# A change to a kernel

A Trainium2 kernel in Tile. Each change is traced through the code before it is run; then its result is given, and at the end why.

## The inputs

From the reference program:

~~~python
D_MODEL = 1024
BATCH = 1
SEQ = 4096
DEPTH = 1
DEC_BATCH = 1
DEC_SEQ = 1024
PAST_LEN = 128
N_MEM = 256
HEAD_DIM = 64
D_HY = 384
N_ATT_HEADS = 6
D_ATT = N_ATT_HEADS * HEAD_DIM
N_MEM_HEADS = 4
D_MEM = N_MEM_HEADS * HEAD_DIM
D_MIX = D_HY + D_ATT + D_MEM
D_IN = 3 * D_HY + 3 * D_ATT + D_MEM + D_MIX
FILTER_BANDS = 16
FILTER_EMB = 1 + 2 * FILTER_BANDS
FILTER_HIDDEN = 64
DECAY_TARGET = 1e-2
FAST_DECAY_PCT = 0.3
SLOW_DECAY_PCT = 1.5
DILATED_CONFIGS = ((128, 1), (512, 4), (2048, 16))
N_BUCKETS = 32
MAX_DISTANCE = 1024
RMS_EPS = 1e-6
NEG_INF = -1e30
kernel_name = 'hymba_hyena_dilated_memxattn_encoder'
_drawn_inputs = setup_inputs
def setup_inputs(seed: int = 0) -> dict:
    key = jax.random.key(seed)
    ks = jax.random.split(key, 24)
    f32 = jnp.float32
    nrm = lambda k, shape, s: jax.random.normal(k, shape, f32) * s
    gain = lambda k, shape: 1.0 + 0.02 * jax.random.normal(k, shape, f32)
    return {
        'x_prompt': jax.random.normal(ks[0], (BATCH, SEQ, D_MODEL), f32),
        'x_sample': jax.random.normal(ks[1], (DEC_BATCH, DEC_SEQ, D_MODEL), f32),
        'mem_prompt': jax.random.normal(ks[2], (BATCH, N_MEM, D_MODEL), f32),
        'mem_sample': jax.random.normal(ks[3], (DEC_BATCH, N_MEM, D_MODEL), f32),
        'norm_in': gain(ks[4], (DEPTH, D_MODEL)),
        'w_in': nrm(ks[5], (DEPTH, D_MODEL, D_IN), D_MODEL ** -0.5),
        'hy_conv_w': nrm(ks[6], (DEPTH, 3, 3 * D_HY), 3 ** -0.5),
        'hy_conv_b': nrm(ks[7], (DEPTH, 3 * D_HY), 0.02),
        'hy_filt_w1': nrm(ks[8], (DEPTH, FILTER_EMB, FILTER_HIDDEN), FILTER_EMB ** -0.5),
        'hy_filt_b1': nrm(ks[9], (DEPTH, FILTER_HIDDEN), 0.02),
        'hy_filt_freq': gain(ks[10], (DEPTH, FILTER_HIDDEN)),
        'hy_filt_w2': nrm(ks[11], (DEPTH, FILTER_HIDDEN, FILTER_HIDDEN), FILTER_HIDDEN ** -0.5),
        'hy_filt_b2': nrm(ks[12], (DEPTH, FILTER_HIDDEN), 0.02),
        'hy_filt_w3': nrm(ks[13], (DEPTH, FILTER_HIDDEN, 2 * D_HY), FILTER_HIDDEN ** -0.5),
        'hy_skip': nrm(ks[14], (DEPTH, D_HY), 1.0),
        'att_q_norm': gain(ks[15], (DEPTH, HEAD_DIM)),
        'att_k_norm': gain(ks[16], (DEPTH, HEAD_DIM)),
        'mem_norm': gain(ks[17], (DEPTH, D_MODEL)),
        'w_mem_kv': nrm(ks[18], (DEPTH, D_MODEL, 2 * D_MEM), D_MODEL ** -0.5),
        'mem_q_norm': gain(ks[19], (DEPTH, HEAD_DIM)),
        'mem_k_norm': gain(ks[20], (DEPTH, HEAD_DIM)),
        'w_out': nrm(ks[21], (DEPTH, D_MIX, D_MODEL), D_MIX ** -0.5),
        'rel_bias': nrm(ks[22], (N_BUCKETS, N_ATT_HEADS), 0.1),
    }
def setup_inputs(seed=0):
    import zlib
    import numpy as np
    out = dict(_drawn_inputs(seed))
    spreads = {}
    factors = {'norm_in': 3.165,
     'hy_conv_b': 3.739,
     'hy_filt_b1': 4.713,
     'hy_filt_freq': 6.913,
     'hy_filt_b2': 4.14,
     'att_q_norm': 49.01,
     'att_k_norm': 38.614,
     'mem_norm': 21.779,
     'mem_q_norm': 22.235,
     'mem_k_norm': 22.53,
     'rel_bias': 64.0}
    for name, (base, spread) in spreads.items():
        noise = np.random.default_rng([zlib.crc32(name.encode()), seed]).standard_normal(out[name].shape)
        drawn = base * np.exp(spread * noise) if base else spread * noise
        out[name] = __import__('jax').numpy.asarray(drawn.astype(out[name].dtype))
    for name, factor in factors.items():
        out[name] = (out[name] * factor).astype(out[name].dtype)
    return out
~~~

## The kernel

This version passes the check below. Parts that the changes do not touch are left out, as marked.

~~~python
import math
from contextlib import ExitStack
import numpy as np
import concourse.bass as bass
import concourse.tile as tile
from concourse import mybir
from concourse._compat import with_exitstack
from concourse.bass_isa import ReduceOp
from concourse.masks import make_identity
F32 = mybir.dt.float32
F32R = mybir.dt.float32r
F16 = mybir.dt.float16
I32 = mybir.dt.int32
AF = mybir.ActivationFunctionType
ALU = mybir.AluOpType
AX = mybir.AxisListType
PSUM = bass.MemoryType.PSUM
DRAM = bass.MemoryType.DRAM
P = 128
DM = 1024
KC = DM // P
DH = 384
H = 6
HM = 4
E = 64
NMEM = 256
EPS = 1e-6
NEG = -1e30
CONFIGS = ((128, 1), (512, 4), (2048, 16))
C_QH, C_QL, C_MQ, C_K = 0, 768, 1152, 1664
ROW = C_K + 768
E1 = E + 1
VH = H * E1
VW = VH + DH
YW = VH + H
N1 = 128
TWO_PI = 2.0 * math.pi
MAGIC = 12582912.0
def _split16(a):
    a = np.asarray(a, np.float64)
    hi = a.astype(np.float16)
    lo = (a - hi.astype(np.float64)).astype(np.float16)
    return hi, lo
def shape_constants(L):
    f32 = np.float32
    N = 2 * L
    NB = N // N1
# ... lines 48 to 59 left out
    def w_of(k1):
        ph = -TWO_PI * ((np.outer(n2, k2) / NB) % 1.0 + ((n2[:, None] * k1) % N) / N)
        return np.cos(ph), np.sin(ph)
    def real_of(k1):
        wr, wi = w_of(k1)
        return np.block([[wr, wi], [-wi, wr]]), np.block([[wr.T, -wi.T], [wi.T, wr.T]]) * 0.5
    q = P // (2 * NB)
    G = -(-K1 // q)
# ... lines 68 to 94 left out
def common_constants():
# ... lines 96 to 108 left out
    c["delta"] = np.ascontiguousarray(np.tile(np.abs(lin)[None, :], (P, 1)))
# ... lines 110 to 120 left out
    c["mask"] = np.tile(np.where(np.abs(rel) <= 64, 0.0, NEG).astype(np.float32)[None], (H, 1))
# ... lines 122 to 124 left out
IDLE_F, K_F, C_FFN = 50000, 2.6, 1800
K_C, IDLE_1, IDLE_2, IDLE_3, IDLE_M = 1.35, (34000, 28000), (9000, 16000), 18000, 60000
K_A, IDLE_A, GATE_IDLE = 0.77, 35000, 0
LAG_I, WS_BUFS = 7, 6
MIX, K_Q = 0.3, 0.77
AHEAD = 2
GP = 6000000
PREP_AT = 0, 2, 4, 6
def weave(tc, *streams):
    live = [[g, 0.0, p] for g, p in streams]
    while live:
        s = min(live, key=lambda v: v[1])
        tc.cur_priority = s[2]
        try:
            s[1] += next(s[0])
        except StopIteration:
            live.remove(s)
        s[2] = tc.cur_priority
def scaled(gen, k):
    for cost in gen:
        yield cost * (k() if callable(k) else k)
def pipe(n, *stages):
    for t in range(n + max(lag for lag, _ in stages)):
        for lag, stage in stages:
            if 0 <= t - lag < n:
                yield from stage(t - lag)
class Layer:
    def __init__(self, ctx, tc, x, out, seqs):
        self.tc, self.nc = tc, tc.nc
        self.x, self.out, self.seqs = x, out, seqs
        self.const = ctx.enter_context(tc.tile_pool(name="const", bufs=1))
        self.dram = ctx.enter_context(tc.tile_pool(name="dram", bufs=1, space=DRAM))
        self.hts, self.rows, self.vrows = {}, {}, {}
        self.yc, self.ym, self.gt = {}, {}, {}
        self.s_d, self.x0_d, self.as_d, self.bs, self.cv = {}, {}, {}, {}, {}
        self.kmT, self.vm, self.rn = {}, {}, {}
    def ld(self, out, in_):
        self.nc.sync.dma_start(out=out, in_=in_)
    def st(self, out, in_):
        self.nc.sync.dma_start(out=out, in_=in_)
    def rsqrt(self, pool, v, n, tag):
        nc = self.nc
        y = pool.tile([P, n], F32, tag=tag + "y", name="rs_y")
        t = pool.tile([P, n], F32, tag=tag + "t", name="rs_t")
        nc.vector.reciprocal(t, v)
        nc.scalar.activation(out=y, in_=t, func=AF.Sqrt)
        nc.vector.tensor_tensor(out=t, in0=y, in1=y, op=ALU.mult)
        nc.vector.scalar_tensor_tensor(out=t, in0=t, scalar=-0.5, in1=v, op0=ALU.mult, op1=ALU.mult)
        nc.vector.scalar_tensor_tensor(out=y, in0=t, scalar=1.5, in1=y, op0=ALU.add, op1=ALU.mult)
        return y
    def pow2(self, out, m):
        self.nc.vector.tensor_single_scalar(
            out=out.bitcast(I32), in_=m.bitcast(I32), scalar=0x7F800000, op=ALU.bitwise_and
        )
    def wsplit(self, pool, parts, S, gain=None, tag="ws", bufs=3):
        nc = self.nc
        n = len(parts)
        ws = []
        a = pool.tile([P, 4, 4], F32, tag=tag + "a", name="wsa", bufs=2)
        for j, (src, _, _) in enumerate(parts):
            w = pool.tile([P, KC, P], F32, tag=tag, name="ws", bufs=bufs)
            self.ld(w, src)
            if gain is not None:
                nc.gpsimd.tensor_tensor(out=w, in0=w, in1=gain.unsqueeze(2).to_broadcast([P, KC, P]), op=ALU.mult)
            nc.vector.tensor_reduce(
                out=a[:, 0, j:j + 1], in_=w, axis=AX.XY, op=ALU.max, apply_absolute_value=True
            )
            ws.append(w)
        nc.gpsimd.partition_all_reduce(a[:, 1, :n], a[:, 0, :n], P, ReduceOp.max)
        nc.vector.tensor_scalar_max(a[:, 1, :n], a[:, 1, :n], 1e-30)
        self.pow2(a[:, 2, :n], a[:, 1, :n])
        nc.vector.tensor_scalar_mul(S, a[:, 2, :n], 1.0 / 16.0)
        nc.vector.reciprocal(a[:, 3, :n], S)
        for j, (_, dhi, dlo) in enumerate(parts):
            w = ws[j]
            nc.scalar.activation(out=dhi, in_=w, func=AF.Identity, scale=a[:, 3, j:j + 1])
            for k in range(0, KC, 4):
                nc.vector.scalar_tensor_tensor(
                    out=dlo[:, k:k + 4], in0=w[:, k:k + 4], scalar=a[:, 3, j:j + 1], in1=dhi[:, k:k + 4],
                    op0=ALU.mult, op1=ALU.subtract,
                )
    def wparts(self, src, cols, dst):
        return [
            (src[:, c:c + P].rearrange("(k p) n -> p k n", p=P), dst[:, :, 0, d * P:(d + 1) * P],
             dst[:, :, 1, d * P:(d + 1) * P])
            for d, c in cols
        ]
    def mm3(self, out, lh, ll, rh, rl, n, pick_l, pick_r, cols=512):
        nc = self.nc
        for k in range(n):
            nc.tensor.matmul(out, pick_l(lh, k), pick_r(rh, k), start=(k == 0), stop=False)
            nc.tensor.matmul(out, pick_l(lh, k), pick_r(rl, k), start=False, stop=False)
            nc.tensor.matmul(out, pick_l(ll, k), pick_r(rh, k), start=False, stop=(k == n - 1))
            yield 3 * 0.425 * cols
    def setup(self):
        nc, c, x = self.nc, self.const, self.x
        self.ident = c.tile([P, P], F32, name="ident")
        make_identity(nc, self.ident)
        self.ident16 = c.tile([P, P], F16, name="ident16")
        nc.vector.tensor_copy(self.ident16, self.ident)
        self.ones = c.tile([P, P], F32, name="ones")
        nc.vector.memset(self.ones, 1.0)
        self.g_in = c.tile([P, KC], F32, name="g_in")
        self.ld(self.g_in, x["norm_in"][0].rearrange("(k p) -> p k", p=P))
        self.cinv = {}
        for i, (off, L) in enumerate(self.seqs):
            self.kmT[i] = c.tile([P, 2 * HM, NMEM], F16, name=f"kmT{i}")
            self.vm[i] = c.tile([P, 2, HM * E1 + HM * E], F16, name=f"vm{i}")
            self.rows[i] = self.dram.tile([L, ROW], F16, name=f"rows{i}")
            self.vrows[i] = self.dram.tile([L, VW], F16, name=f"vrows{i}")
            self.s_d[i] = self.dram.tile([3, P, L], F32, name=f"s_d{i}")
            self.x0_d[i] = self.dram.tile([3, P, L], F32, name=f"x0_d{i}")
            self.cv[i] = self.dram.tile([3, P, L], F32, name=f"cv{i}")
            NB = 2 * L // N1
            G = -(-65 // (P // (2 * NB)))
            self.as_d[i] = self.dram.tile([P, NB, 768], F16, name=f"as_d{i}")
            self.as_d[i, "k"] = self.dram.tile([P, NB, 768], F16, name=f"as_k{i}")
            self.bs[i] = self.dram.tile([P, G, 768], F16, name=f"bs{i}")
            self.yc[i] = [self.dram.tile([L, YW], F32, name=f"yc{i}_{j}") for j in range(3)]
            self.ym[i] = self.dram.tile([L, 256], F32, name=f"ym{i}")
            self.gt[i] = [self.dram.tile([P, KC, 512], F32, name=f"gt{i}_{b}") for b in range(L // 512)]
            for b in range(L // 512):
                self.hts[i, b] = self.dram.tile([P, 4, 16, P], F16, name=f"hts{i}_{b}")
    def setup_late(self):
        nc, c, x = self.nc, self.const, self.x
        self.g_mem = c.tile([P, KC], F32, name="g_mem")
        self.ld(self.g_mem, x["mem_norm"][0].rearrange("(k p) -> p k", p=P))
        self.S_v = c.tile([P, H], F32, name="S_v")
        self.S_mem = c.tile([P, 4], F32, name="S_mem")
        gains = c.tile([P, 4, E], F32, name="gains")
        for i, nm in enumerate(("att_q_norm", "att_k_norm", "mem_q_norm", "mem_k_norm")):
            self.ld(gains[:, i], x[nm][0].partition_broadcast(P))
        self.gk = c.tile([P, 2, E], F32, name="gk")
        nc.vector.tensor_tensor(out=self.gk, in0=gains[:, 0:4:2], in1=gains[:, 1:4:2], op=ALU.mult)
        a = c.tile([P, 2, 4], F32, name="gsc")
        for i in range(2):
            nc.vector.tensor_reduce(
                out=a[:, i, 0:1], in_=self.gk[:, i], axis=AX.X, op=ALU.max, apply_absolute_value=True
            )
        nc.vector.tensor_scalar_max(a[:, :, 0:1], a[:, :, 0:1], 1e-30)
        self.pow2(a[:, :, 1:2], a[:, :, 0:1])
        nc.vector.reciprocal(a[:, :, 2:3], a[:, :, 1:2])
        for i in range(2):
            nc.vector.tensor_scalar_mul(self.gk[:, i], self.gk[:, i], a[:, i, 2:3])
        self.lsc = c.tile([P, 2, 3], F32, name="lsc")
        nc.vector.tensor_scalar_mul(self.lsc[:, :, 0:1], a[:, :, 1:2], E ** -0.5)
        nc.vector.tensor_scalar_mul(self.lsc[:, :, 1:2], a[:, :, 2:3], E ** 0.5)
        nc.vector.tensor_scalar_mul(self.lsc[:, :, 2:3], a[:, :, 1:2], -(E ** -0.5))
        self.dft = c.tile([P, 4, P], F16, name="dft")
        self.ld(self.dft, x["dft"].rearrange("p (a b) -> p a b", a=4))
        for i in range(len(self.seqs)):
            self.cinv[i] = c.tile([P, 2, 64], F16, name=f"cinv{i}")
            self.ld(self.cinv[i], x[f"cinv{i}"].rearrange("p (a b) -> p a b", a=2))
    def norm_rows(self, pool, srcs, batch):
        nc = self.nc
        xts = []
        for src in srcs:
            xts.append(pool.tile([P, DM], F32, tag="xt", name="xt", bufs=4))
            self.ld(xts[-1], src)
        for t0 in range(0, len(srcs), batch):
            v = pool.tile([P, batch], F32, tag=f"nv{batch}", name="nv", bufs=2)
            xns = []
            for t in range(batch):
                xn = pool.tile([P, DM], F32, tag="xn", name="xn", bufs=4)
                nc.scalar.activation(out=xn, in_=xts[t0 + t], func=AF.Square, accum_out=v[:, t:t + 1])
                xns.append(xn.bitcast(F16))
            nc.vector.tensor_scalar(out=v, in0=v, scalar1=1.0 / DM, scalar2=EPS, op0=ALU.mult, op1=ALU.add)
            r = self.rsqrt(pool, v, batch, f"n{batch}")
            for t, xn in enumerate(xns):
                xt = xts[t0 + t]
                nc.scalar.activation(out=xn[:, :DM], in_=xt, func=AF.Identity, scale=r[:, t:t + 1])
                nc.vector.scalar_tensor_tensor(
                    out=xn[:, DM:], in0=xt, scalar=r[:, t:t + 1], in1=xn[:, :DM], op0=ALU.mult, op1=ALU.subtract
                )
                yield xn
    def prep_block(self, pool, i, b, hT, batch):
        srcs = [self.x[f"x{i}"][t * P:(t + 1) * P, :] for t in range(4 * b, 4 * b + 4)]
        for t, xn in enumerate(self.norm_rows(pool, srcs, batch)):
            self.nc.sync.dma_start_transpose(out=hT[:, t], in_=xn)
            if t == 3:
                self.st(self.hts[i, b], hT)
            yield
    def qkv_weights(self, pool, wpool):
        nc = self.nc
        self.hA = [pool.tile([P, 16, P], F16, tag=f"r{j}", name=f"hA{j}", bufs=1) for j in range(3)]
        self.wA = [
            pool.tile([P, KC, 2, w], F16, tag=f"w{j}", name=f"wA{j}", bufs=1) for j, w in enumerate((512, 512, 384))
        ]
        self.mem23 = pool
        win = self.x["w_in"][0]
        src_cols = (
            [1152 + P * j for j in range(3)] + [2304 + P * j for j in range(2)]
            + [1536 + P * j for j in range(3)] + [1920 + P * j for j in range(3)]
        )
        S = self.const.tile([P, 11], F32, name="S_w")
        self.S2 = self.const.tile([P, 16], F32, name="S2")
        self.Sr = Sr = self.const.tile([P, 16], F32, name="Sr")
        for js, wA in zip(((0, 1, 2, 3), (4, 5, 6, 7), (8, 9, 10)), self.wA):
            parts = self.wparts(win, [(d, src_cols[j]) for d, j in enumerate(js)], wA)
            self.wsplit(wpool, parts, S[:, js[0]:js[-1] + 1], self.g_in, bufs=4)
            for j in js:
                dst = Sr[:, 2 * j:2 * j + 2] if j < 8 else self.S_v[:, 2 * j - 16:2 * j - 14]
                nc.vector.tensor_copy(dst, S[:, j:j + 1].to_broadcast([P, 2]))
        nc.vector.scalar_tensor_tensor(out=self.S2, in0=Sr, scalar=1.0 / E, in1=Sr, op0=ALU.mult, op1=ALU.mult)
    def qkv(self, pool, ps, extra):
        nc = self.nc
        S2, Sr = self.S2, self.Sr
        tiles = [(i, b) for i, (off, L) in enumerate(self.seqs) for b in range(L // P)]
        starts = (0, 512, 1024)
        zss, hs = {}, {}
        def load(n):
            i, b = tiles[n]
            hs[n] = self.hA[n % 3]
            self.ld(hs[n], self.hts[i, b // 4][:, b % 4])
        def products(n, gi):
            c0, wA = starts[gi], self.wA[gi]
            w, h = wA.shape[3], hs[n]
            if gi == 0:
                if n + 1 < len(tiles):
                    load(n + 1)
                zss[n] = pool.tile([P, 1024], F32, tag="zs", name="zs", bufs=2)
            z = ps.tile([P, 512], F32, tag="d", name="z", bufs=2)
            yield from self.mm3(
                z[:, :w], 0, 1, 0, 1, KC, lambda a, k: h[:, KC * a + k, :], lambda a, k: wA[:, k, a, :], w
            )
            if c0 < 1024:
                nc.scalar.activation(out=zss[n][:, c0:c0 + w], in_=z[:, :w], func=AF.Copy)
            else:
                self.v_rows(pool, tiles[n], z)
            if gi == 1:
                self.qk_rows(pool, tiles[n], zss.pop(n))
        load(0)
        end = len(tiles) - 2
        for n in range(end):
            if n >= len(tiles) // 2:
                self.tc.cur_priority += 100000
                next(extra, None)
                self.tc.cur_priority -= 100000
            for gi in range(3):
                yield from products(n, gi)
            self.row_done(tiles[n])
        for gi in range(3):
            for n in range(end, len(tiles)):
                yield from products(n, gi)
            self.gate_fetch(gi)
        for t in tiles[end:]:
            self.row_done(t)
    def row_done(self, t):
        if (t[1] + 1) * P == self.seqs[t[0]][1]:
            self.done.add(t[0])
    def v_rows(self, pool, t, zv):
        nc = self.nc
        i, b = t
        vr = pool.tile([P, VW], F16, tag="vr", name="vr", bufs=2)
        vh = vr[:, :VH].rearrange("p (h e) -> p h e", e=E + 1)
        vz = zv[:, :DH].rearrange("p (h e) -> p h e", e=E)
        nc.gpsimd.memset(vh[:, :, E:E + 1], 1.0)
        nc.scalar.activation(out=vh[:, :, 0:E], in_=vz, func=AF.Copy)
        nc.vector.tensor_tensor(
            out=vr[:, VH:].rearrange("p (h e) -> p h e", e=E), in0=vz, in1=vh[:, :, 0:E], op=ALU.subtract
        )
        self.st(self.vrows[i][b * P:(b + 1) * P, :], vr)
    def qk_rows(self, pool, t, zs):
        nc = self.nc
        i, b = t
        S2, Sr = self.S2, self.Sr
        sq = pool.tile([P, 1024], F32, tag="sq", name="sq", bufs=1)
        nc.gpsimd.tensor_tensor(out=sq, in0=zs, in1=zs, op=ALU.mult)
        v = pool.tile([P, 16], F32, tag="hv", name="hv", bufs=2)
        nc.vector.reduce_sum(out=v, in_=sq.rearrange("p (h e) -> p h e", e=E), axis=AX.X)
        nc.vector.tensor_tensor(out=v, in0=v, in1=S2, op=ALU.mult)
        nc.vector.tensor_scalar_add(v, v, EPS)
        r = self.rsqrt(pool, v, 16, "h")
        nc.vector.tensor_tensor(out=r, in0=r, in1=Sr, op=ALU.mult)
        qn = zs.rearrange("p (h e) -> p h e", e=E)
        nc.vector.tensor_tensor(out=qn, in0=qn, in1=r.unsqueeze(2).to_broadcast([P, 16, E]), op=ALU.mult)
        nc.gpsimd.tensor_tensor(
            out=qn[:, 10:16], in0=qn[:, 10:16],
            in1=self.gk[:, 0].unsqueeze(1).to_broadcast([P, 6, E]), op=ALU.mult,
        )
        rw = pool.tile([P, ROW], F16, tag="rw", name="rw", bufs=2)
        rqh = rw[:, C_QH:C_QL].rearrange("p (h a e) -> p h a e", a=2, e=E)
        rql = rw[:, C_QL:C_MQ].rearrange("p (h e) -> p h e", e=E)
        rm = rw[:, C_MQ:C_K].rearrange("p (h a e) -> p h a e", a=2, e=E)
        rk = rw[:, C_K:ROW].rearrange("p (h b e) -> p h b e", b=4, e=E)
        kn = qn[:, 10:16].rearrange("p (h b) e -> p h b e", b=2)
        for a in range(2):
            nc.scalar.activation(out=rqh[:, :, a, :], in_=qn[:, 0:6], func=AF.Copy)
        nc.vector.tensor_tensor(out=rql, in0=qn[:, 0:6], in1=rqh[:, :, 0, :], op=ALU.subtract)
        nc.scalar.activation(out=rm[:, :, 0, :], in_=qn[:, 6:10], func=AF.Copy)
        nc.vector.tensor_tensor(out=rm[:, :, 1, :], in0=qn[:, 6:10], in1=rm[:, :, 0, :], op=ALU.subtract)
        nc.scalar.activation(out=rk[:, :, 0:4:3, :], in_=kn, func=AF.Copy)
        nc.gpsimd.tensor_tensor(out=rk[:, :, 1:3, :], in0=kn, in1=rk[:, :, 0:4:3, :], op=ALU.subtract)
        self.st(self.rows[i][b * P:(b + 1) * P, :], rw)
    def memory_kv(self, pool, ps):
        nc, x = self.nc, self.x
        wm = pool.tile([P, KC, 2, 512], F16, name="wm", bufs=1)
        S = self.S_mem
        for j in (0, 2):
            self.wsplit(
                pool, self.wparts(x["w_mem_kv"][0], [(j + d, (j + d) * P) for d in range(2)], wm), S[:, j:j + 2],
                self.g_mem,
            )
        Sr = pool.tile([P, 2, 4], F32, name="Srm", bufs=1)
        for j in range(2):
            nc.vector.tensor_copy(Sr[:, 0, 2 * j:2 * j + 2], S[:, j:j + 1].to_broadcast([P, 2]))
        nc.vector.scalar_tensor_tensor(out=Sr[:, 1], in0=Sr[:, 0], scalar=1.0 / E, in1=Sr[:, 0], op0=ALU.mult, op1=ALU.mult)
        self.S_vm = self.const.tile([P, HM], F32, name="S_vm")
        for j in range(2):
            nc.vector.tensor_copy(self.S_vm[:, 2 * j:2 * j + 2], S[:, 2 + j:3 + j].to_broadcast([P, 2]))
        todo = [(i, b) for i in range(len(self.seqs)) for b in range(2)]
        hTs = []
        for xn in self.norm_rows(pool, [x[f"mem{i}"][b * P:(b + 1) * P, :] for i, b in todo], 4):
            hT = pool.tile([P, 16, P], F16, tag="hT", name="hT", bufs=4)
            nc.sync.dma_start_transpose(out=hT, in_=xn)
            hTs.append(hT)
        yield IDLE_M
        for n, (i, b) in enumerate(todo):
            hT = hTs[n]
            z = ps.tile([P, 512], F32, tag="e", name="z", bufs=2)
            yield from self.mm3(z, 0, 1, 0, 1, KC, lambda a, k: hT[:, KC * a + k, :], lambda a, k: wm[:, k, a, :])
            sq = pool.tile([P, 256], F32, tag="sq", name="sq", bufs=1)
            nc.scalar.activation(out=sq[:, 0:256], in_=z[:, :256], func=AF.Square)
            v = pool.tile([P, 4], F32, tag="mv", name="mv", bufs=2)
            nc.vector.reduce_sum(out=v, in_=sq[:, 0:256].rearrange("p (h e) -> p h e", e=E), axis=AX.X)
            nc.vector.tensor_tensor(out=v, in0=v, in1=Sr[:, 1], op=ALU.mult)
            nc.vector.tensor_scalar_add(v, v, EPS)
            r = self.rsqrt(pool, v, 4, "m")
            nc.vector.tensor_tensor(out=r, in0=r, in1=Sr[:, 0], op=ALU.mult)
            kn = pool.tile([P, 4, E], F32, tag="kn", name="kn", bufs=1)
            nc.vector.tensor_tensor(
                out=kn, in0=z[:, :256].rearrange("p (h e) -> p h e", e=E),
                in1=r.unsqueeze(2).to_broadcast([P, 4, E]), op=ALU.mult,
            )
            nc.vector.tensor_tensor(
                out=kn, in0=kn, in1=self.gk[:, 1].unsqueeze(1).to_broadcast([P, 4, E]), op=ALU.mult
            )
            rw = pool.tile([P, 2, HM, 2, E], F16, tag="mrw", name="mrw", bufs=1)
            for a in range(2):
                nc.scalar.activation(out=rw[:, 0, :, a, :], in_=kn, func=AF.Copy)
            for a in range(2):
                nc.vector.tensor_tensor(out=rw[:, 1, :, a, :], in0=kn, in1=rw[:, 0, :, a, :], op=ALU.subtract)
            nc.sync.dma_start_transpose(
                out=self.kmT[i][:, :, b * P:(b + 1) * P], in_=rw.rearrange("p a h b e -> p (a h b e)")
            )
            vh = self.vm[i][:, b, :HM * E1].rearrange("p (h e) -> p h e", e=E1)
            vz = z[:, 256:512].rearrange("p (h e) -> p h e", e=E)
            nc.gpsimd.memset(vh[:, :, E:E1], 1.0)
            nc.scalar.activation(out=vh[:, :, 0:E], in_=vz, func=AF.Copy)
            nc.vector.tensor_tensor(
                out=self.vm[i][:, b, HM * E1:].rearrange("p (h e) -> p h e", e=E), in0=vz, in1=vh[:, :, 0:E],
                op=ALU.subtract,
            )
            yield 0
    def bias_tables(self, pool, ps):
        nc, x, c = self.nc, self.x, self.const
        oh = pool.tile([32, 3, 3 * P], F32, name="oh", bufs=1)
        self.ld(oh, x["onehot"].rearrange("p (a b) -> p a b", a=3))
        rb = pool.tile([32, H], F32, name="rb", bufs=1)
        self.ld(rb, x["rel_bias"])
        mask = pool.tile([H, 3 * P], F32, name="mask", bufs=1)
        self.ld(mask, x["mask"])
        yield 6000
        self.tab_d = self.dram.tile([3, H, P * 384], F32, name="tab_d")
        for cf in range(3):
            e = ps.tile([P, 512], F32, tag="e", name="e", bufs=2)
            nc.tensor.matmul(e[:H, :384], rb, oh[:, cf, :], start=True, stop=True)
            t = pool.tile([H, 384], F32, tag="tb", name="tb", bufs=3)
            nc.vector.scalar_tensor_tensor(
                out=t, in0=e[:H, :384], scalar=self.lsc[:H, 0, 1:2], in1=mask, op0=ALU.mult, op1=ALU.add
            )
            self.st(self.tab_d[cf].rearrange("h (p x) -> h p x", x=384), t.unsqueeze(1).to_broadcast([H, P, 384]))
            yield 700
    def hyena_filter(self, pool, psf):
        nc, x = self.nc, self.x
        small = pool.tile([P, 5], F32, name="fsm", bufs=1)
        for j, nm in enumerate(("hy_filt_b1", "hy_filt_freq", "hy_filt_b2")):
            for a in range(2):
                self.ld(small[64 * a:64 * a + 64, j:j + 1], x[nm][0].unsqueeze(1))
        nc.vector.tensor_tensor(out=small[:, 3:4], in0=small[:, 0:1], in1=small[:, 1:2], op=ALU.mult)
        nc.vector.tensor_tensor(out=small[:, 4:5], in0=small[:, 2:3], in1=small[:, 1:2], op=ALU.mult)
        w1 = pool.tile([66, P], F32, name="fw1", bufs=1)
        w2 = pool.tile([P, P], F32, name="fw2", bufs=1)
        nc.vector.memset(w1, 0.0)
        nc.vector.memset(w2, 0.0)
        for a in range(2):
            self.ld(w1[33 * a:33 * a + 33, 64 * a:64 * a + 64], x["hy_filt_w1"][0])
            self.ld(w2[64 * a:64 * a + 64, 64 * a:64 * a + 64], x["hy_filt_w2"][0])
        w3 = pool.tile([P, DH], F32, tag="kt", name="fw3", bufs=2)
        for a in range(2):
            self.ld(w3[64 * a:64 * a + 64, :], x["hy_filt_w3"][0][:, a * DH:(a + 1) * DH])
        m = pool.tile([P, 6], F32, name="fm", bufs=1)
        nc.vector.tensor_reduce(out=m[:, 0:1], in_=w3, axis=AX.X, op=ALU.max, apply_absolute_value=True)
        nc.gpsimd.partition_all_reduce(m[:, 1:2], m[:, 0:1], P, ReduceOp.max)
        nc.vector.tensor_scalar_max(m[:, 1:2], m[:, 1:2], 1e-18)
        self.pow2(m[:, 2:3], m[:, 1:2])
        nc.vector.tensor_scalar_mul(m[:, 2:3], m[:, 2:3], 1.0 / 16.0)
        nc.vector.reciprocal(m[:, 3:4], m[:, 2:3])
        w3s = pool.tile([P, 2, DH], F16, name="fw3s", bufs=1)
# ... lines 524 to 529 left out
        delta = pool.tile([P, DH], F32, tag="kt", name="delta", bufs=2)
        self.ld(delta, x["delta"])
        yield from self.filter_time(pool, psf, small, w1, w2, w3s, delta, m)
    def filter_time(self, pool, psf, small, w1, w2, w3s, delta, m):
        nc, x = self.nc, self.x
        hid, dec, step, ksum = {}, {}, {}, {}
        for i, (off, L) in enumerate(self.seqs):
            hid[i] = pool.tile([P, L], F32, name=f"hid{i}", bufs=1)
            tneg = pool.tile([P, 2], F32, name=f"tneg{i}", bufs=1)
            self.ld(tneg, x[f"tneg{i}"])
            dec[i] = pool.tile([P, DH], F32, name=f"dec{i}", bufs=1)
            nc.scalar.activation(out=dec[i], in_=delta, func=AF.Exp, scale=tneg[:, 0:1])
            step[i] = pool.tile([P, DH], F32, name=f"step{i}", bufs=1)
            nc.scalar.activation(out=step[i], in_=delta, func=AF.Exp, scale=tneg[:, 1:2])
            ksum[i] = pool.tile([P, DH], F32, name=f"ksum{i}", bufs=1)
        bd = [pool.tile([P, 2, 8, P], F16, name=f"bd{j}", bufs=1) for j in range(2)]
        for j in range(2):
            nc.gpsimd.memset(bd[j], 0.0)
        def sin_layer(dst, src_ps, frb):
            a = pool.tile([P, 512], F32, tag="fa", name="fa", bufs=2)
            r = pool.tile([P, 512], F32, tag="fr", name="fr", bufs=2)
# ... lines 551 to 563 left out
        def first(n):
            i, b = blocks[n]
            ft = pool.tile([66, 512], F32, tag="ft", name="ft", bufs=2)
            self.ld(ft, x[f"feats{i}"][:, b * 512:(b + 1) * 512])
            p1 = psf.tile([P, 512], F32, tag="e", name="p1", bufs=2)
            nc.tensor.matmul(p1, w1, ft, start=True, stop=True)
            yield C_FFN
            h1s[n] = pool.tile([P, 512], F32, tag="h1", name="h1", bufs=3)
            sin_layer(h1s[n], p1, small[:, 3:4])
        def second(n):
            i, b = blocks[n]
            p2 = psf.tile([P, 512], F32, tag="f", name="p2", bufs=3)
            nc.tensor.matmul(p2, w2, h1s.pop(n), start=True, stop=True)
            yield C_FFN
            sin_layer(hid[i][:, b * 512:(b + 1) * 512], p2, small[:, 4:5])
# ... lines 579 to 600 left out
        def taps(n):
# ... lines 602 to 605 left out
            f = psf.tile([P, 512], F32, tag="e", name="f", bufs=2)
# ... lines 607 to 610 left out
            kt = pool.tile([P, DH], F32, tag="kt", name="kt", bufs=2)
            nc.vector.tensor_tensor(out=kt, in0=f[:, :DH], in1=dec[i], op=ALU.mult)
            nc.gpsimd.tensor_tensor(out=dec[i], in0=dec[i], in1=step[i], op=ALU.mult)
            ks = kss[n] = pool.tile([P, 2, DH], F16, tag="ks", name="ks", bufs=3)
# ... lines 615 to 621 left out
        def stage1(n):
            i, n2 = cols[n]
            if n2 % 4 == 0:
                avs[0] = pool.tile([P, 4, 2, DH], F16, tag="fav", name="fav", bufs=1)
            av, ks = avs[0], kss.pop(n)
            a1 = psf.tile([P, 512], F32, tag="f", name="a1", bufs=3)
# ... lines 628 to 637 left out
        for i in range(len(self.seqs)):
            kn = psf.tile([P, 512], F32, tag="e", name="kn", bufs=2)
            nc.tensor.matmul(kn[:, :DH], self.ones, ksum[i], start=True, stop=True)
            yield 650
            v = pool.tile([P, DH], F32, tag="kt", name="kv", bufs=2)
            nc.vector.tensor_scalar(out=v, in0=kn[:, :DH], scalar1=m[:, 4:5], scalar2=None, op0=ALU.add)
            self.rn[i] = self.const.tile([P, DH], F32, name=f"rn{i}")
            nc.vector.tensor_scalar_mul(self.rn[i], self.rsqrt(pool, v, DH, "kr"), 128.0 / 16.0)
    def groups_of(self, i):
        NB = 2 * self.seqs[i][1] // N1
        return NB, P // (2 * NB)
    def load_stage(self, pool, i, src, g0, n, tag, nb, bufs=2):
        nc = self.nc
        NB, q = self.groups_of(i)
        if q == 1:
            t = pool.tile([P, nb, 768], F16, tag=tag, name=tag, bufs=bufs)
# ... lines 654 to 657 left out
        t = pool.tile([P, nb, 768], F16, tag=tag, name=tag, bufs=bufs)
# ... lines 659 to 676 left out
    def batches(self, i, nb):
        NB, q = self.groups_of(i)
        if q > 1:
            return [(g, min(nb, 17 - g)) for g in range(0, 17, nb)]
        return [(0, 1)] + [(g, min(nb, 64 - g)) for g in range(1, 64, nb)] + [(64, 1)]
    def hyena_weights(self, pool, wpool):
        nc, x = self.nc, self.x
        wh = pool.tile([P, KC, 2, 1152], F16, name="wh", bufs=1)
        cw = pool.tile([P, 9, 3], F32, name="cw", bufs=1)
        cb = pool.tile([P, 9], F32, name="cb", bufs=1)
        self.hy = wh, cw, cb
        for js in ((0,), (3, 6), (1, 4, 7), (2, 5, 8)):
            sh = pool.tile([P, len(js)], F32, name=f"Sh{js[0]}", bufs=1)
            self.wsplit(wpool, self.wparts(x["w_in"][0], [(j, j * P) for j in js], wh), sh, self.g_in, bufs=WS_BUFS)
            if js[0] == 0:
                for j in range(3):
                    self.ld(cw[:, :, j], x["hy_conv_w"][0][j].rearrange("(c p) -> p c", p=P))
                self.ld(cb, x["hy_conv_b"][0].rearrange("(c p) -> p c", p=P))
            for n, j in enumerate(js):
                nc.vector.tensor_scalar_mul(cw[:, j], cw[:, j], sh[:, n:n + 1])
            yield
    def hyena_proj(self, pool, ps):
        nc = self.nc
        tail = pool.tile([P, 9, 2], F32, name="tail", bufs=1)
        self.smax = {}
        blocks = [(i, b) for i, (off, L) in enumerate(self.seqs) for b in range(L // 512)]
        def load(n, batch=1):
            hT = pool.tile([P, 4, 16, P], F16, tag="hB", name="hB", bufs=2)
            return hT, self.prep_block(pool, *blocks[n], hT, batch)
        self.tc.cur_priority -= 1500000
        with self.pool("p1w", side="right") as wpool:
            ws = self.hyena_weights(pool, wpool)
            nxt, prep = load(0, 4)
            for _ in prep:
# ... lines 711 to 716 left out
        for n, (i, b) in enumerate(blocks):
            L = self.seqs[i][1]
            nb = L // 512
            if b == 0:
                self.smax[i] = self.const.tile([P, 3, nb], F32, name=f"smax{i}")
# ... lines 722 to 728 left out
            for c in range(3):
                us = []
                for g in range(3):
# ... lines 732 to 734 left out
                    z = ps.tile([P, 512], F32, tag="d", name="zh", bufs=2)
# ... lines 736 to 740 left out
                    zb = pool.tile([P, 516], F32, tag="zb", name="zb", bufs=2)
# ... lines 742 to 750 left out
                    u = pool.tile([P, 514], F32, tag=f"u{g}", name="u", bufs=1)
# ... lines 752 to 768 left out
    def att_tiles(self):
        out = []
        for i, (off, L) in enumerate(self.seqs):
            for cf, (win, dil) in enumerate(CONFIGS):
                n = L // dil
                if n == 64:
# ... lines 775 to 786 left out
    def load_group(self, pool, g):
# ... lines 788 to 791 left out
        qT = g["qT"] = pool.tile([P, 9, 256], F16, tag="qT", name="qT", bufs=AHEAD + 1)
# ... lines 793 to 795 left out
        kT = pool.tile([P, 6, 384], F16, tag="kT", name="kT", bufs=AHEAD + 1)
        nk = g["k1"] - g["k0"]
        v = pool.tile([P, 3, VW], F16, tag="v", name="v", bufs=2)
# ... lines 799 to 804 left out
        else:
# ... lines 806 to 811 left out
            g["chunks"] = {s: j for j, s in enumerate(cuts)}
            full = [j for j, (s, e) in enumerate(zip(cuts, ends)) if e - s == 128]
            part = [j for j, (s, e) in enumerate(zip(cuts, ends)) if e - s != 128]
            if full:
                f0, nf = full[0], len(full)
# ... lines 817 to 824 left out
    def work_list(self):
        def spread(a, b, start=0.0):
            keyed = [(n / len(a), 0, n, g) for n, g in enumerate(a)]
            keyed += [(start + (1.0 - start) * (n + 0.5) / len(b), 1, n, g) for n, g in enumerate(b)]
            return [v[3] for v in sorted(keyed, key=lambda v: v[:3])]
        groups = self.att_tiles()
        out = []
        for i, (off, L) in enumerate(self.seqs):
            mine = [g for g in groups if g["seq"] == i]
            mine = spread(mine, [dict(seq=i, mem=True, q0=256 * b, nq=256) for b in range(L // 256)])
            out = spread(out, mine, MIX) if out else mine
        return out
    def attention(self, pool, ps):
        nc = self.nc
        zero = pool.tile([P, 256], F32, name="zero", bufs=1)
# ... lines 840 to 848 left out
        tiles = [(gi, t) for gi, g in enumerate(groups) for t in range(g["nq"] // P)]
        state = {}
        def scores(n):
# ... lines 852 to 880 left out
            pt = st["pt"] = pool.tile([P, H, 256], F32, tag="pt", name="pt", bufs=4)
            st["y"] = pool.tile([P, YW], F32, tag="y", name="y", bufs=4)
            mx = st["mx"] = pool.tile([P, H], F32, tag="mx", name="mx", bufs=4)
            qs = slice(t * P, (t + 1) * P)
            for heads in units:
                s = ps.tile([P, 2, 256], F32, tag="e", name="s", bufs=2)
# ... lines 887 to 907 left out
        def exps(n):
            st = state[n]
            nh, y, pt, W = st["H"], st["y"], st["pt"], st["W"]
            nc.vector.tensor_scalar_mul(y[:, VH:VH + nh], st["mx"][:, :nh], -1.0)
            for h in range(nh):
                nc.scalar.activation(out=pt[:, h, :W], in_=pt[:, h, :W], func=AF.Exp, bias=y[:, VH + h:VH + h + 1])
                yield 0
        def turns(n):
# ... lines 916 to 918 left out
            for pr in range(st["H"] // 2):
                tt = ps.tile([P, 2, 2, P], F32, tag="f", name="tt", bufs=3)
# ... lines 921 to 923 left out
                th = pool.tile([P, 2, 2, P], F16, tag="th", name="th", bufs=4)
                tl = pool.tile([P, 2, 2, P], F16, tag="tl", name="tl", bufs=4)
# ... lines 926 to 937 left out
        def values(n):
# ... lines 939 to 941 left out
            yp = ps.tile([P, 512], F32, tag="g", name="yp", bufs=1)
# ... lines 943 to 967 left out
    def attended(self, pool, st, yp):
        nc = self.nc
        g, q0, y = st["g"], st["q0"], st["y"]
        if st["mem"]:
            sm = pool.tile([P, HM], F32, tag="sm", name="sm", bufs=3)
# ... lines 973 to 988 left out
    def gate_prep(self, pool):
        self.wgd = self.dram.tile([P, 8, KC * 2 * P], F16, name="wgd")
        self.Sg = self.const.tile([P, 8], F32, name="Sg")
        for j in range(8):
            w = pool.tile([P, KC, 2, P], F16, tag="wgp", name="wgp", bufs=1)
            self.wsplit(pool, self.wparts(self.x["w_in"][0], [(0, 2560 + j * P)], w), self.Sg[:, j:j + 1], self.g_in, tag="gws", bufs=1)
            self.st(self.wgd[:, j, :], w.rearrange("p k a n -> p (k a n)"))
            yield
    def gate_fetch(self, step):
# ... lines 998 to 1000 left out
        def chunks(*where):
            for j, tag in where:
                w = self.wg[j] = pool.tile([P, KC, 2, P], F16, tag=tag, name="wg", bufs=1)
                self.ld(w, self.wgd[:, j, :].rearrange("p (k a n) -> p k a n", k=KC, a=2))
# ... lines 1005 to 1007 left out
        if step < 2:
            self.hG.append(pool.tile([P, 4, 16, P], F16, tag=f"w{step}", name="hG", bufs=1))
            self.gate_block(step)
        else:
            chunks((2, "r0"), (3, "r1"), (4, "r2"))
            w = pool.tile([P, 3, KC, 2, P], F16, tag="w2", name="wg", bufs=1)
# ... lines 1014 to 1017 left out
    def gate_block(self, n):
        i, b = [(i, b) for i, (off, L) in enumerate(self.seqs) for b in range(L // 512)][n]
        self.ld(self.hG[n % 2], self.hts[i, b])
        return self.hG[n % 2]
    def gates(self, pool, ps):
# ... lines 1023 to 1026 left out
        for n, (i, b) in enumerate(blocks):
# ... lines 1028 to 1030 left out
            for j in range(8):
                z = ps.tile([P, 512], F32, tag="d", name="zg", bufs=2)
# ... lines 1033 to 1037 left out
                o = pool.tile([P, 512], F32, tag="go", name="go", bufs=3)
                nc.scalar.activation(out=o, in_=z, func=AF.Identity, scale=Sg[:, j:j + 1])
                self.st(self.gt[i][b][:, j, :], o)
    def long_conv(self, ps, i):
        nc, x = self.nc, self.x
        L = self.seqs[i][1]
        NB, q = self.groups_of(i)
        nb = L // 512
        m = self.const.tile([P, 3, 4], F32, name=f"lm{i}")
# ... lines 1047 to 1052 left out
        with self.pool("pc1") as sub:
            s16 = sub.tile([P, 3, 2 * L], F16, name="s16", bufs=1)
            for t0 in range(0, L, 1024):
                for c in range(3):
                    sv = s16[:, c].rearrange("p (a l) -> p a l", a=2)
                    t = sub.tile([P, 1024], F32, tag="sl", name="sl", bufs=2)
# ... lines 1059 to 1071 left out
        with self.pool("pc3") as sub:
            big = sub.tile([P, 3, L], F32, name="big", bufs=1)
            yield from self.conv_stage3(sub, ps, i, big, m)
    def conv_stage1(self, pool, ps, i, s16):
        nc = self.nc
        L = self.seqs[i][1]
# ... lines 1078 to 1080 left out
        def turn(n2):
            tp = ps.tile([P, 1024], F16, tag="f", name="tp", bufs=3)
            for c in range(3):
                nc.tensor.transpose(tp[:, c * P:(c + 1) * P], views[c][:, n2, :], self.ident16)
            yield 180
            tss[n2] = pool.tile([P, DH], F16, tag="ts", name="ts", bufs=3)
            nc.scalar.activation(out=tss[n2], in_=tp[:, :DH], func=AF.Copy)
        def stage1(n2):
            if n2 % 4 == 0:
                avs[0] = pool.tile([P, 4, 2, DH], F16, tag="av", name="av", bufs=2)
            av, ts = avs[0], tss.pop(n2)
            a1 = ps.tile([P, 512], F32, tag="e", name="a1", bufs=2)
            nc.tensor.matmul(a1[:, :DH], self.dft[:, 2, :], ts, start=True, stop=False)
            nc.tensor.matmul(a1[:, :DH], self.dft[:, 3, :], ts, start=False, stop=True)
            yield 330
            nc.scalar.activation(out=av[:, n2 % 4, 0], in_=a1[:, :DH], func=AF.Copy)
            nc.vector.tensor_tensor(out=av[:, n2 % 4, 1], in0=a1[:, :DH], in1=av[:, n2 % 4, 0], op=ALU.subtract)
            if n2 % 4 == 3:
                self.st(self.as_d[i][:, n2 - 3:n2 + 1, :], av.rearrange("p n a c -> p n (a c)"))
        yield from pipe(NB, (2, stage1), (0, turn))
    def conv_stage2(self, pool, ps, i):
        nc, x = self.nc, self.x
        NB, q = self.groups_of(i)
        PASSES = ((0, 0), (0, 1), (1, 0))
# ... lines 1105 to 1109 left out
        def load(nb):
            g0, n = batches[nb]
            w = loaded[nb] = {}
            w["k"] = self.load_stage(pool, i, self.as_d[i, "k"], g0, n, "fk2", 4)
            w["x"] = self.load_stage(pool, i, self.as_d[i], g0, n, "fa2", 4)
            w["m"] = pool.tile([P, 4, 2, 2, P], F16, tag="mt", name="mt", bufs=3)
            self.ld(w["m"][:, :n], x[f"mats{i}"][g0:g0 + n].rearrange("g p (m a b) -> p g m a b", m=2, a=2))
        load(0)
        def spectrum(g):
# ... lines 1119 to 1123 left out
            kt = kts[g] = pool.tile([P, 2, DH], F32, tag="kt", name="kt", bufs=3)
            kp = ps.tile([P, 512], F32, tag="e", name="kp", bufs=2)
# ... lines 1126 to 1137 left out
        def product(g):
# ... lines 1139 to 1141 left out
            xp = ps.tile([P, 512], F32, tag="f", name="xp", bufs=3)
# ... lines 1143 to 1148 left out
            t = [pool.tile([P, DH], F32, tag=f"p{v}", name="p", bufs=2) for v in range(2)]
# ... lines 1150 to 1157 left out
            yy = yys[g] = pool.tile([P, 2, DH], F16, tag="yy", name="yy", bufs=LAG_I)
            nc.scalar.activation(out=yy[:, 0], in_=t[0], func=AF.Copy)
            nc.gpsimd.tensor_tensor(out=yy[:, 1], in0=t[0], in1=yy[:, 0], op=ALU.subtract)
        def inverse(g):
# ... lines 1162 to 1164 left out
            if j == 0:
                w["o"] = pool.tile([P, 4, 2, DH], F16, tag="bo", name="bo", bufs=2)
            bo = w["o"]
            bp = ps.tile([P, 512], F32, tag="e", name="bp", bufs=2)
# ... lines 1169 to 1176 left out
    def conv_stage3(self, pool, ps, i, out, m):
        nc = self.nc
        L = self.seqs[i][1]
# ... lines 1180 to 1182 left out
        def load(n0):
            bt = pool.tile([P, nbat, 768], F16, tag="bt", name="bt", bufs=2)
# ... lines 1185 to 1198 left out
        for n0 in range(0, NB, nbat):
# ... lines 1200 to 1202 left out
            for c in range(3):
                o = ps.tile([P, nbat, 64], F32, tag="f", name="o", bufs=3)
# ... lines 1205 to 1216 left out
    def out_weights(self, pool, wpool):
        nc, x = self.nc, self.x
        self.wo = wo = pool.tile([P, KC, 2, DM], F32R, name="wo", bufs=1)
        for k in range(KC):
            w = wpool.tile([P, DM], F32, tag="wos", name="wos", bufs=2)
            self.ld(w, x["w_out"][0][k * P:(k + 1) * P, :])
            nc.scalar.activation(out=wo[:, k, 0], in_=w, func=AF.Copy)
            nc.vector.tensor_tensor(out=wo[:, k, 1], in0=w, in1=wo[:, k, 0].bitcast(F32), op=ALU.subtract)
    def output(self, lpool, rpool, ps):
        nc, x, wo = self.nc, self.x, self.wo
        skip = lpool.tile([P, 3], F32, name="skip", bufs=1)
        self.ld(skip, x["hy_skip"][0].rearrange("(c p) -> p c", p=P))
        B = 256
        blocks = [(i, b) for i, (off, L) in enumerate(self.seqs) for b in range(L // B)]
        def hy(n):
# ... lines 1232 to 1235 left out
            for nm, d in (("hc", self.cv[i]), ("hs", self.s_d[i]), ("hx", self.x0_d[i])):
                t = pool.tile([P, 3, B], F32, tag=nm, name=nm, bufs=1)
                self.ld(t, d[:, :, sl].rearrange("c p l -> p c l"))
                ld3.append(t)
            g = pool.tile([P, KC, B], F32, tag="gg", name="gg", bufs=1)
# ... lines 1241 to 1249 left out
            mx = pool.tile([P, 3, B], F32, tag="mxh", name="mxh", bufs=1)
            nc.gpsimd.tensor_tensor(out=mx, in0=cvt, in1=g[:, 0:3], op=ALU.mult)
            return g, mx
        def merge(n, t):
# ... lines 1254 to 1256 left out
            y3 = pool.tile([P, 3, YW], F32, tag="y3", name="y3", bufs=2)
            for j in range(3):
                self.ld(y3[:, j], self.yc[i][j][t0:t0 + P])
            ya = pool.tile([P, 640], F32, tag="ya", name="ya", bufs=2)
            self.ld(ya[:, DH:640], self.ym[i][t0:t0 + P])
            xr = pool.tile([P, DM], F32, tag="xr", name="xr", bufs=2)
            self.ld(xr, x[f"x{i}"][t0:t0 + P, :])
            w = pool.tile([P, 3, H], F32, tag="mw", name="mw", bufs=2)
            d = pool.tile([P, 3, H], F32, tag="md", name="md", bufs=2)
# ... lines 1266 to 1297 left out
        def mixed(k):
# ... lines 1299 to 1302 left out
            hi = rpool.tile([P, KC, P], F32R, tag="mhi", name="mhi", bufs=2)
            lo = rpool.tile([P, KC, P], F32R, tag="mlo", name="mlo", bufs=2)
            mm = rpool.tile([P, 5, P], F32, tag="mm", name="mm", bufs=2)
            for c0, nchunk in ((0, 4), (4, 1)):
                tp = ps.tile([P, 4, P], F32, tag="f", name="ot", bufs=3)
# ... lines 1308 to 1318 left out
        for k, (n, t) in enumerate(todo):
# ... lines 1320 to 1325 left out
            for hf in range(2):
# ... lines 1327 to 1330 left out
                o = ps.tile([P, 512], F32, tag="d", name="oo", bufs=2)
# ... lines 1332 to 1340 left out
    def load_tables(self, pool):
        nc = self.nc
        self.tab = []
        for cf in range(3):
            t = pool.tile([P, H, 256], F32, name=f"tab{cf}", bufs=1)
# ... lines 1346 to 1351 left out
        bm = pool.tile([P, P], F32, name="bm", bufs=1)
        self.ld(bm, self.x["bmask"])
        self.tabp = pool.tile([P, H, P], F32, name="tabp", bufs=1)
# ... lines 1355 to 1357 left out
    def pool(self, name, space=None, side=None):
        kw = {"space": space} if space is not None else {}
        return self.tc.tile_pool(name=name, bufs=1, side=side, reuse_waits="tile", **kw)
    def run(self):
        with self.tc.manual_schedule(engines={mybir.EngineType.PE}):
            self.phases()
    def phases(self):
# ... lines 1365 to 1368 left out
        def sub(gen, side=None):
            with self.pool("sub", side=side) as pool:
                yield from gen(pool)
        with self.pool("ps", PSUM) as ps:
            with self.pool("p1") as pool:
                def filters():
                    yield IDLE_F
                    self.setup_late()
                    yield from scaled(sub(lambda p: self.hyena_filter(p, ps), "right"), K_F)
                    yield from scaled(sub(lambda p: self.bias_tables(p, ps), "right"), K_F)
# ... lines 1379 to 1381 left out
            def dense():
                with self.pool("p2a", side="right") as wpool:
                    with self.pool("p2w", side="right") as tpool:
                        self.qkv_weights(wpool, tpool)
                    tc.cur_priority = 5 * step
                    with self.pool("p2", side="right") as pool:
                        yield from self.qkv(pool, ps, self.gate_prep(wpool))
                    tc.cur_priority = 8 * step
                    self.gating = True
                    with self.pool("p3g", side="right") as pool:
                        yield from self.gates(pool, ps)
            def side():
                for i in range(last + 1):
                    yield from scaled(self.long_conv(ps, i), K_C)
                yield from sub(lambda p: self.memory_kv(p, ps))
                tc.cur_priority = 6 * step
                with self.pool("p3") as pool:
                    yield from scaled(self.attention(pool, ps), lambda: K_A if self.gating else K_Q)
            weave(tc, (dense(), 3 * step), (side(), 4 * step))
            tc.cur_priority = 9 * step
            with self.pool("p4w") as wpool:
                with self.pool("p4s") as tpool:
                    self.out_weights(wpool, tpool)
                with self.pool("p4l") as lpool, self.pool("p4r", side="right") as rpool:
                    for _ in self.output(lpool, rpool, ps):
                        pass
@with_exitstack
def tile_layer(ctx: ExitStack, tc: tile.TileContext, x, out, seqs):
    Layer(ctx, tc, x, out, seqs).run()
_SEQS = ((0, 4096), (4096, 1024))
_PARAMS = [
# ... lines 1413 to 1416 left out
def device_inputs(inputs, seqs, xs, mems):
    arrays = {n: np.ascontiguousarray(inputs[n]) for n in _PARAMS}
    arrays.update(common_constants())
    for i, (off, L) in enumerate(seqs):
        arrays[f"x{i}"] = np.ascontiguousarray(np.asarray(inputs[xs[i]]).reshape(L, DM))
        arrays[f"mem{i}"] = np.ascontiguousarray(np.asarray(inputs[mems[i]]).reshape(NMEM, DM))
        for k, v in shape_constants(L).items():
            arrays[f"{k}{i}"] = v
    return {k: np.ascontiguousarray(v) for k, v in arrays.items()}
def kernel(**inputs):
# ... lines 1427 to 1432 left out
    for name, a in arrays.items():
        feed[f"in_{name}"] = a
        aps[name] = nc.dram_tensor(f"in_{name}", a.shape, mybir.dt.from_np(a.dtype), kind="ExternalInput").ap()
    outs = [nc.dram_tensor(f"out_{i}", (L, DM), F32, kind="ExternalOutput").ap() for i, (_, L) in enumerate(seqs)]
# ... lines 1437 to 1443 left out
~~~

## The check

Each version is built for the chip and then run in the instruction-level simulator with its race detector on. The run must end, and the outputs must be finite and agree with the reference within bounds. A version can fail by a data race, a semaphore race, a deadlock, NaN or inf, wrong values, a read of memory that it has not written, or a refusal by the build. The simulator fills memory that was never written with NaN and refuses most reads of bytes that still belong to an earlier tile. Tile gives a tile its slot at its first write; tiles of one tag take their slots in the order in which the code first writes them, while other ready work may be reordered; a deadlock over slots is found when the kernel is built.

## Change 1, to the kernel above

~~~diff
--- before.py
+++ after.py
@@ -319,9 +319,9 @@
         S = self.const.tile([P, 11], F32, name="S_w")
         self.S2 = self.const.tile([P, 16], F32, name="S2")
         self.Sr = Sr = self.const.tile([P, 16], F32, name="Sr")
-        for js, wA in zip(((0, 1, 2, 3), (4, 5, 6, 7), (8, 9, 10)), self.wA):
-            parts = self.wparts(win, [(d, src_cols[j]) for d, j in enumerate(js)], wA)
-            self.wsplit(wpool, parts, S[:, js[0]:js[-1] + 1], self.g_in, bufs=4)
+        for js in ((0, 1), (2, 3), (4, 5), (6, 7), (8, 9, 10)):
+            parts = self.wparts(win, [(j % 4, src_cols[j]) for j in js], self.wA[js[0] // 4])
+            self.wsplit(wpool, parts, S[:, js[0]:js[-1] + 1], self.g_in, bufs=3)
             for j in js:
                 dst = Sr[:, 2 * j:2 * j + 2] if j < 8 else self.S_v[:, 2 * j - 16:2 * j - 14]
                 nc.vector.tensor_copy(dst, S[:, j:j + 1].to_broadcast([P, 2]))
~~~

### Trace

1. The diff is one hunk in `qkv_weights`. It touches:
 - the group list: three groups of 4, 4 and 3 column chunks become five, of 2, 2, 2, 2 and 3;
 - destination: `zip` with `self.wA` becomes `self.wA[js[0] // 4]`, and the chunk slot `d` from `enumerate` becomes `j % 4`;
 - tag `ws` in pool `p2w`: `bufs=4` becomes `bufs=3`. Tag `wsa` (`bufs=2`) is now taken five times instead of three. The slice of `S` per call narrows.

2. Destinations, trip by trip.
 - Group (0,1): `js[0] // 4` = 0, `j % 4` = 0, 1, so `wA[0]` columns 0:256.
 - Group (2,3): 2 // 4 = 0, slots 2, 3, columns 256:512 of `wA[0]`, whose width is 512.
 - Group (4,5): index 1, slots 0, 1. Group (6,7): index 1, slots 2, 3.
 - Group (8,9,10): index 2, slots 0, 1, 2, columns 0:384 of the width-384 tile.
 
 Does any chunk stay unwritten before `products` reads `wA[:, k, a, :]`? The widths 512, 512 and 384 are covered, hi by the `activation` into `dhi` and lo by the two-step `k` loop into `dlo`. Each `(j % 4, src_cols[j])` equals the old `(d, src_cols[j])`, since the old groups began at 0, 4 and 8. Same bytes, same sources.

3. `S[:, js[0]:js[-1] + 1]` gives 0:2, 2:4, 4:6, 6:8, 8:11, widths equal to `n = len(parts)`. Inside `wsplit`, `tensor_scalar_mul(S, a[:, 2, :n], 1.0 / 16.0)` then has matching shapes. Could a scale depend on group membership? `a[:, 0, j:j + 1]` is a maximum over one `w`, and `partition_all_reduce` works on `a[:, 0, :n]` per column across partitions. Power of two, S and reciprocal are columnwise. Each chunk keeps its own scale, so the numbers are unchanged.

4. Within `a` of [P, 4, 4], columns at and past `n` are not written. Are they read? Every use is `:n` or `j:j + 1` with j < n, so no unwritten column is touched. n of 2 and 3 also fit the four columns.

5. Slots of `ws`. All `n` tiles of one call are live together: they are loaded in the first loop and last read in the second.
 - With `bufs=3`, call 1 takes slots for chunks 0, 1; call 2's chunk 2 takes the third, and chunk 3 must wait for a release of chunk 0.
 - Chunk 0 is released after its `dlo` operations, which need call 1's all-reduce over chunks 0 and 1. Both loads stand before chunk 3's in code order.
 - Middle, call 4: chunks 6 and 7 wait on chunks 3 and 4. Chunk 4's scale needs chunk 5, whose slot comes from chunk 2. All earlier calls.
 - Last, call 5: chunks 8, 9, 10 wait for 5, 6, 7, all of calls 3 and 4. Three tiles in three slots.
 
 Could a load wait on work that itself needs a later load? That needs n > bufs; the largest n is 3, so no cycle.

6. The loads all go through `nc.sync`. The release of its slot rests on VectorE, ScalarE and GpSimd work whose inputs are earlier loads plus `self.g_in`, loaded in `setup`. Nothing behind the waiting load is required.

7. `wsa` with two slots: call 3 reuses call 1's. Its first write is the `tensor_reduce`; call 1's last reader is the `dlo` of chunk 1, which needs nothing from call 3. Closes.

8. Consumers of `S`: j < 8 copies to `Sr[:, 2j:2j+2]`, covering 0:16; j = 8, 9, 10 go to `S_v` 0:2, 2:4, 4:6. `S2` is computed after the loop and reads a full `Sr`. Two calls writing disjoint parts of one `wA` tile or of `S` are tracked accesses, ordered where needed.

9. Operand rules: `partition_all_reduce` on widths 2 and 3 is also the form `memory_kv` and `hyena_weights` produce. All operands sit in SBUF, with whole-partition starts, so no quadrant or PSUM bank question arises. Space: `p2w` loses one [P, 8, 128] F32 tile, 4 KiB per partition, and nothing grows. No TensorE instruction is added, so the manually ordered engine is as before. `phases` is partly left out, but the printed `p2w` use is closed before `p2` opens.

10. No fault found. The riskiest new access is chunk 10's load into the third and last `ws` slot of a three-part call; it closes on `for js in ((0, 1), (2, 3), (4, 5), (6, 7), (8, 9, 10))` against `bufs=3`, where no call exceeds three. The version is expected to pass with identical values.

Verdict before the run: it passes the check (chance of passing: 95 in 100).

### Result

The version passed the check.

## Why change 1 passed

A near version deadlocked:

~~~text
DeadlockException: Deadlock detected!
Tile ws_5910 (needed by I-5911, InstDMACopy from kernel.py::162) is waiting for a slot of tag 'ws' (without tag= or offset=, a tile's tag is its name) of pool 'p2w' (bufs=3); all of that tag's slots are held by ws_5898, ws_5902, ws_5906.
Tile wg_16214 (needed by I-16215, InstDMACopy from kernel.py::162) is waiting for a slot of tag 'r0' of pool 'p2a' (bufs=1); all of that tag's slots are held by hA0_5888.
Tile wg_16216 (needed by I-16217, InstDMACopy from kernel.py::162) is waiting for a slot of tag 'r1' of pool 'p2a' (bufs=1); all of that tag's slots are held by hA1_5889.
[cut]
~~~

From that version to this one:

~~~diff
--- before.py
+++ after.py
@@ -320,6 +320,6 @@
         self.S2 = self.const.tile([P, 16], F32, name="S2")
         self.Sr = Sr = self.const.tile([P, 16], F32, name="Sr")
-        for js, wA in zip(((0, 1, 2, 3), (4, 5, 6, 7), (8, 9, 10)), self.wA):
-            parts = self.wparts(win, [(d, src_cols[j]) for d, j in enumerate(js)], wA)
+        for js in ((0, 1), (2, 3), (4, 5), (6, 7), (8, 9, 10)):
+            parts = self.wparts(win, [(j % 4, src_cols[j]) for j in js], self.wA[js[0] // 4])
             self.wsplit(wpool, parts, S[:, js[0]:js[-1] + 1], self.g_in, bufs=3)
             for j in js:
~~~

The easiest place to break is tag `ws`, cut from four slots to three. `wsplit` loads every part in its first loop. It keeps each `w` until the second loop reads it again for `dhi` and `dlo`, and those reads need `a[:, 3, :n]`, computed only after all parts are loaded. So one call needs as many slots as it has parts.

The line that keeps this right is `for js in ((0, 1), (2, 3), (4, 5), (6, 7), (8, 9, 10)):`. The largest call has three parts, and a part that waits for a slot waits on a tile of an earlier call.

The near version kept `(0, 1, 2, 3)` with `bufs=3`. Its message says `ws_5910` waits while `ws_5898, ws_5902, ws_5906` hold all slots: likely the fourth part of the first call, whose three siblings cannot be released before the reduction that needs it. The `r0` and `r1` waits are likely consequences further down. The rule comes from the code and the message.

The regrouping keeps the data in place: `j % 4` and `self.wA[js[0] // 4]` give the old destinations, and each scale column depends on its own part only.

On a chip. No chip run of this version is shown, and a pass in the simulator leaves that open.

The trace in hindsight. The forecast was right. Step 5 decided it, with "That needs n > bufs; the largest n is 3"; the near version, with n = 4 and three slots, shows that limit. One false detail stands in step 1: "The slice of `S` per call narrows". The first four slices are two wide where the old ones were four, but the last, 8:11, stays three wide; step 3 lists it correctly. The counts in steps 2, 5 and 8 hold on recount, and the 4 KiB in step 9 is 8 × 128 × 4 bytes. The pass settles, when the kernel is built, the slot order of `ws` and `wsa` and, for the simulator only, that the outputs stay within the check's bounds; that the values are identical rests on the code. No step rested on left-out lines for its finding; step 9 mentions `phases` but uses its printed part.

To carry over. When a tag's `bufs` is lowered or its callers are regrouped, compare it with the number of tiles one call holds at once: here `wsplit` keeps every part until its second loop, so the largest group must not exceed `bufs`. Check too that the new index arithmetic gives the old destinations.
